# A change to a kernel

A Trainium2 kernel in Tile for eight cores. Each change is traced through the code before it is run; then its result is given, and at the end why.

## The inputs

From the reference program:

~~~python
D_MODEL = 1024
BATCH = 1
SEQ = 128
DEPTH = 1
DEC_BATCH = 1
DEC_SEQ = 1024
PAST_LEN = 128
GRID_W = 64
HEAD_SIZE = 64
D_RWKV = D_MODEL // 2
N_HEADS_RWKV = D_RWKV // HEAD_SIZE
D_CONV = D_MODEL // 2
CONV_WIDTH = 3
LORA_DECAY = 64
LORA_ICLR = 64
D_FF = 2816
N_DIR = 2
N_MOD = 9
N_NORMS = 6
EPS_RMS = 1e-6
EPS_GN = 64e-5
HALF_STEP = 0.5
D_IN = 4 * D_RWKV + 3 * D_CONV + 2 * D_MODEL
kernel_name = "bidir_rwkv7_shortconv_macaron_prefix_dit_step"
_first_inputs = setup_float32
_narrow_inputs = setup_float32
~~~

The reference program's inputs, by name, type and shape, before any split over the cores:

~~~text
x_prompt: bfloat16 [1, 128, 1024]
x_sample: bfloat16 [1, 1024, 1024]
c: bfloat16 [1, 1024]
state_rwkv: bfloat16 [1, 1, 2, 8, 64, 64]
c_ctx: bfloat16 [1024]
w_mod: bfloat16 [1, 1024, 9216]
b_mod: bfloat16 [1, 9216]
norm_g: bfloat16 [1, 6, 1024]
ffn1_w13: bfloat16 [1, 1024, 5632]
ffn1_w2: bfloat16 [1, 2816, 1024]
ffn2_w13: bfloat16 [1, 1024, 5632]
ffn2_w2: bfloat16 [1, 2816, 1024]
w_in: bfloat16 [1, 1024, 5632]
mu_shift: bfloat16 [1, 2, 2, 1024]
decay_w0: bfloat16 [1, 2, 512]
decay_w1: bfloat16 [1, 2, 1024, 64]
decay_w2: bfloat16 [1, 2, 64, 512]
iclr_a0: bfloat16 [1, 2, 512]
iclr_a1: bfloat16 [1, 2, 1024, 64]
iclr_a2: bfloat16 [1, 2, 64, 512]
k_k: bfloat16 [1, 512]
k_a: bfloat16 [1, 512]
r_k: bfloat16 [1, 8, 64]
gn_gain: bfloat16 [1, 512]
gn_bias: bfloat16 [1, 512]
conv_w: bfloat16 [1, 3, 512]
conv_b: bfloat16 [1, 512]
w_branch_a: bfloat16 [1, 512, 1024]
w_branch_b: bfloat16 [1, 512, 1024]
w_out: bfloat16 [1, 1024, 1024]
~~~

## The kernel

This version passes the check below. Parts that the changes do not touch are left out, as marked.

~~~python
import math
from contextlib import ExitStack
import concourse.bass as bass
import concourse.tile as tile
from concourse import mybir
from concourse.libnrt import PhysicalAddress
from concourse.replica_groups import get_dma_mask_from_physical, logical_to_physical_core_id
BF = mybir.dt.bfloat16
F32 = mybir.dt.float32
ACT = mybir.ActivationFunctionType
ALU = mybir.AluOpType
AX = ("core_a", "core_b", "hbm")
GROUPS = [list(range(8))]
NW = 148
NI = 146
# ... lines 16 to 33 left out
def _body(tc, ins, outs, es):
    nc = tc.nc
    V, S, G, T, SP = nc.vector, nc.scalar, nc.gpsimd, nc.tensor, nc.sync
    cp = es.enter_context(tc.tile_pool(name="const", bufs=1))
    wp = es.enter_context(tc.tile_pool(name="wts", bufs=5))
    sp = es.enter_context(tc.tile_pool(name="work", bufs=1))
    rp = es.enter_context(tc.tile_pool(name="rot", bufs=2))
    pa = es.enter_context(tc.tile_pool(name="pacc", bufs=1, space=bass.MemoryType.PSUM))
    pm = es.enter_context(tc.tile_pool(name="pmm", bufs=5, space=bass.MemoryType.PSUM))
    def ctile(shape, dt, name):
        return cp.tile(shape, dt, name=name, tag=name)
    ph = {"p": None, "cm": None}
    def phase(name):
        if ph["cm"] is not None:
# ... lines 48 to 53 left out
    def ptile(shape, dt, name):
        return ph["p"].tile(shape, dt, name=name, tag=ALIAS.get(name, name))
# ... lines 56 to 58 left out
    def mm(shape=(128, 512), dt=F32):
        return pm.tile(list(shape), dt, name="mm", tag="mm")
    phase("ph1")
    pid = SP.partition_id()
# ... lines 63 to 77 left out
    par2r = pid % 2
    peer = (pid + 9 - par2r * 2) % 8
    peerg = (pidg + 9 - (pidg % 2) * 2) % 8
    dq = {"after": None, "n": 0, "free": 1, "hist": []}
    SYNC = mybir.DependencyInfo(mybir.DependencyClass.Sync, mybir.DependencyReason.DATA)
    def wdma(out, in_):
        i = SP.dma_start(out=out, in_=in_)
        dq["n"] += 1
        if dq["n"] > dq["free"] and dq["after"] is not None:
            tc.add_manual_dep(i.ins, dq["after"].ins.name, SYNC, reason="order")
            dq["after"] = None
        if len(dq["hist"]) >= 3:
            tc.add_manual_dep(i.ins, dq["hist"][-3].ins.name, SYNC, reason="order")
        dq["hist"].append(i)
# ... lines 92 to 97 left out
    wm1 = weight(True)
    SP.dma_start(out=craw[0:8, :], in_=ins["c_ctx"].rearrange("(k p) -> k p", p=128))
    S.dma_start(out=craw[8:16, :], in_=ins["c"][0].rearrange("(k p) -> k p", p=128))
    SP.dma_start(out=wm1[:, 0:2048].rearrange("p (k c) -> p k c", k=8), in_=wmd[:, :, bass.ds(pid * 256, 256)])
# ... lines 102 to 106 left out
    SP.dma_start(out=xs[:], in_=xs_d[bass.ds(pid * 128, 128), :])
    S.dma_start(out=xp[2:18, :], in_=xp_d[bass.ds(pida * 16, 16), :])
    S.dma_start(out=xp[0:1, :], in_=xs_d[bass.ds((pida * 128 + 128) % 1024, 1), :])
    SP.dma_start(out=xp[1:2, :], in_=xp_d[bass.ds((pid * 16 + 127) % 128, 1), :])
    S.dma_start(out=xp[18:19, :], in_=xp_d[bass.ds((pida * 16 + 16) % 128, 1), :])
    SP.dma_start(out=xp[19:20, :], in_=xs_d[bass.ds((pid * 128 + 1023) % 1024, 1), :])
# ... lines 113 to 118 left out
    idf = ctile([128, 128], F32, "idf")
    idb = ctile([128, 128], BF, "idb")
    G.memset(idf[:], 1.0)
    G.affine_select(out=idf[:], in_=idf[:], pattern=[[-1, 128]], compare_op=ALU.is_equal, fill=0.0, base=0,
# ... lines 123 to 125 left out
    V.tensor_copy(idb[:], idf[:])
    id64 = ctile([128, 64], BF, "id64")
    V.tensor_copy(id64[0:64, :], idb[0:64, 0:64])
    V.tensor_copy(id64[64:128, :], idb[64:128, 64:128])
    onesb = ctile([128, 128], BF, "onesb")
    V.memset(onesb[:], 1.0 / 1024)
    wz = ctile([128, 512], BF, "wz")
    V.memset(wz[:], 0.0)
    def warm(n):
        ps = mm()
        for _ in range(n):
            T.matmul(ps[:], lhsT=onesb[:], rhs=wz[:], start=True, stop=True)
    eps_rms = ctile([128, 1], F32, "eps_rms")
    V.memset(eps_rms[:], 1e-6)
    one_c = ctile([128, 1], F32, "one_c")
    V.memset(one_c[:], 1.0)
    eps_kk = ctile([128, 1], F32, "eps_kk")
    V.memset(eps_kk[:], 1e-12)
    eps_gn = ctile([128, 1], F32, "eps_gn")
    V.memset(eps_gn[:], 64e-5)
    mtab = ctile([128, 10], F32, "mtab")
    V.memset(mtab[:], 1.0)
    V.memset(mtab[:, 0:1], 0.0)
    V.memset(mtab[:, 8:10], 0.0)
    mask_l = ctile([128, 1], F32, "mask_l")
    mask_r = ctile([128, 1], F32, "mask_r")
    V.tensor_copy(mask_l[:], mtab[:, bass.ds(pidv, 1)])
    V.tensor_copy(mask_r[:], mtab[:, bass.ds(pidv + 1, 1)])
    late = {}
    kc = Consts(tc, nc, ctile, rp, idb, id64)
    t1 = mm((128, 1024), BF)
    T.transpose(t1[:, 0:16], craw[:], idb[0:16, 0:16])
    cT = ctile([128, 2, 8], BF, "cT")
# ... lines 159 to 182 stand in the diff
            (recv,) = cc.sems
            inc = cc.remote_dma_broadcast_einops(out_ap, in_ap, remote_sem=recv, repeat=pat)
            cc.wait_inc(recv, inc, acquire=[out_ap])
    def alltoall(out_ap, in_ap, pat):
        with tc.collective(replica_groups=GROUPS, shared_outs=[out_ap], sems=1) as cc:
# ... lines 188 to 194 stand in the diff
        u = rp.tile([128, 8, 2], F32, name="cu", tag="cu")
        V.tensor_scalar(out=u[:], in0=mod[:, 8 * n:8 * n + 8, :], scalar1=(half if half else 1.0),
                        scalar2=(1.0 if plus else 0.0), op0=ALU.mult, op1=ALU.add)
        V.tensor_tensor(out=t[:], in0=u[:], in1=gap, op=ALU.mult)
        return t
    def bcast(name, src, n, lay, eng):
        t = cp.tile([128, 8, n], BF, name=name, tag={"A7b": "A1b", "S7b": "S1b"}.get(name, name))
        cut = 130 if n == NW else 129
        eng.tensor_copy(t[:, :, 0:cut], src[:, :, 1:2].broadcast_to([128, 8, cut]))
        eng.tensor_copy(t[:, :, cut:n], src[:, :, 0:1].broadcast_to([128, 8, n - cut]))
        return t
    def to_feat(x, xs, xp):
        tx = mm((128, 1024), BF)
        for k in range(8):
            T.transpose(tx[:, 128 * k:128 * k + 128], xs[:, 128 * k:128 * k + 128], idb[:])
        V.tensor_copy(x[:, :, 1:129], tx[:].rearrange("p (k t) -> p k t", t=128))
        tx2 = mm((128, 1024), BF)
        for k in range(8):
            T.transpose(tx2[:, 20 * k:20 * k + 20], xp[:, 128 * k:128 * k + 128], idb[0:20, 0:20])
        v2 = tx2[:, 0:160].rearrange("p (k t) -> p k t", t=20)
        V.tensor_copy(x[:, :, 129:148], v2[:, :, 0:19])
        V.tensor_copy(x[:, :, 0:1], v2[:, :, 19:20])
    xT = wtile([128, 8, NW], BF, "xT")
    to_feat(xT, xs, xp)
    pr2 = ptile([55, 128], BF, "pr2")
    lw = ptile([128, 2, 8, 128], BF, "lw")
    l2 = ctile([64, 2, 2, 64], BF, "l2")
    st_in = ctile([128, 64], BF, "st_in")
# ... lines 223 to 227 left out
    for i, nm in enumerate(["k_k", "k_a", "r_k", "gn_gain", "gn_bias"]):
        src = ins[nm][0] if nm != "r_k" else ins[nm][0, 0]
        small.append((pr2[48 + i:49 + i, :].rearrange("o (h j) -> o h j", h=2),
                      src.unsqueeze(0).unsqueeze(1).broadcast_to([1, 2, 64])))
    small.append((pr2[53:54, :], ins["decay_w0"][0].rearrange("d j -> (d j)").unsqueeze(0)))
    small.append((pr2[54:55, :], ins["iclr_a0"][0].rearrange("d j -> (d j)").unsqueeze(0)))
    for d in range(2):
        small.append((l2[:, 0, d, :], ins["decay_w2"][0, d]))
        small.append((l2[:, 1, d, :], ins["iclr_a2"][0, d]))
    small.append((st_in[:], ins["state_rwkv"][0, 0, :, 0].rearrange("d i j -> (d i) j")))
    for d in range(2):
        small.append((lw[:, d, :, 0:64], ins["decay_w1"][0, d].rearrange("(k p) c -> p k c", p=128)))
        small.append((lw[:, d, :, 64:128], ins["iclr_a1"][0, d].rearrange("(k p) c -> p k c", p=128)))
    def load_small(n):
        for _ in range(n):
            o_, i_ = small.pop(0)
            S.dma_start(out=o_, in_=i_)
    def pair_send(out_ap, in_ap):
        with tc.collective(replica_groups=GROUPS, shared_outs=[out_ap], sems=2) as cc:
            recv, passed = cc.sems
            p_ = cc.remote_sem_update_broadcast(passed).ins
            for arm in tc.SwitchCoreId([mybir.EngineType.Pool], n=128):
                dst = logical_to_physical_core_id(arm.logical ^ 1, arm.node_id_4, trn_type="TRN2")
                pa_ = PhysicalAddress.from_phys(dst, node_id=arm.node_id_4)
                cc.remote_dma(out_ap, in_ap, remote_sem=recv, pid=pa_.pnc, routing_id=pa_.rid,
                              dma_engine_mask=get_dma_mask_from_physical(arm.pa.phys, dst))
            cc.wait_inc(recv, 16, acquire=[out_ap])
            cc.wait_inc(passed, p_.remote_sem_inc(), acquire=[out_ap])
    def root_send(oall, os_):
        both = [t[:] for t in oall]
        with tc.collective(replica_groups=GROUPS, shared_outs=both, sems=5) as cc:
# ... lines 259 to 265 stand in the diff
                            for q in range(8)]
# ... lines 267 to 277 stand in the diff
        rb = rp.tile([128, NW], BF, name="rb", tag="rb", bufs=4)
        S.activation(rb[:, 0:n], std[:, 0:n], ACT.Exp, scale=-0.5)
        return rb
    def ones_mm(ps, sq, n, ks):
        for k in ks:
            T.matmul(ps[:, 0:n], lhsT=onesb[:], rhs=sq[:, k, 0:n], start=(k == 0), stop=(k == 7))
    def norm_steps(n, halves, accs, x, y, Cb, Ab=None, Sb=None, h=None):
        sq = rp.tile([128, 8, NW], BF, name="sq", tag="sq", bufs=1)
        ob = rp.tile([128, 8, NW], BF, name="ob", tag="ob", bufs=1)
        xn = rp.tile([128, 8, NW], BF, name="xn", tag="xn", bufs=1) if h is not None else None
        return [HalfNorm(j, cs, accs, x, y, Cb, Ab, Sb, h, sq, ob, xn) for j, cs in enumerate(halves)]
    class HalfNorm:
        def __init__(self, j, cs, accs, x, y, Cb, Ab, Sb, h, sq, ob, xn):
            self.w = cs[1] - cs[0]
            self.cs = slice(*cs)
            self.acc = accs[j]
            self.x, self.y, self.Cb, self.Ab, self.Sb, self.h = x, y, Cb, Ab, Sb, h
            self.sq, self.ob, self.xn = sq, ob, xn
            self.ps = None
        def bank(self, b):
            w, cs, ms = self.w, self.cs, slice(4 * b, 4 * b + 4)
            av = self.acc[b][:, 0:4 * w].rearrange("p (m t) -> p m t", t=w)
            S.activation(self.sq[:, ms, cs], av, ACT.Square)
            V.tensor_tensor(out=self.ob[:, ms, cs], in0=av, in1=self.Cb[:, ms, cs], op=ALU.mult)
        def ones(self, ks, o=0):
            if self.ps is None:
# ... lines 304 to 309 left out
        def full(self, rb):
            return rb[:, 0:self.w].unsqueeze(1).broadcast_to([128, 8, self.w])
        def res(self, rb=None):
            rb, cs = rb or self.rstd(), self.cs
            V.tensor_tensor(out=self.ob[:, :, cs], in0=self.ob[:, :, cs], in1=self.full(rb), op=ALU.mult)
            V.tensor_tensor(out=self.y[:, :, cs], in0=self.ob[:, :, cs], in1=self.x[:, :, cs], op=ALU.add)
# ... lines 316 to 319 left out
        def sums(self):
            self.ones(range(8), self.w)
            self.rb2 = self.rstd(self.w)
        def last(self, f=None):
            self.sums()
# ... lines 325 to 327 left out
        def fin(self):
            cs = self.cs
            V.tensor_tensor(out=self.xn[:, :, cs], in0=self.xn[:, :, cs], in1=self.full(self.rb2), op=ALU.mult)
            V.tensor_tensor(out=self.h[:, :, cs], in0=self.xn[:, :, cs], in1=self.Sb[:, :, cs], op=ALU.add)
    def out_phase(out, st):
        A, B = st
        for m in range(8):
            out(0, m)
            if m % 4 == 3:
                A.bank(m // 4)
        for m in range(8):
            out(1, m)
            if m == 1:
                A.ones(range(8))
                A.rb = A.rstd()
            if m == 3:
                B.bank(0)
                A.res(A.rb)
        B.bank(1)
        A.pre()
        warm(1)
        B.ones(range(8))
        B.rb = B.rstd()
        warm(1)
        A.sums()
        B.res(B.rb)
        A.fin()
        B.pre()
        warm(4)
# ... lines 357 to 363 stand in the diff
            if m == 5:
                add(0, 0)
                A.bank(0)
        add(0, 1)
        A.bank(1)
        for m in range(8):
            out(1, m)
            if m == 1:
                A.ones(range(8))
                A.res()
# ... lines 374 to 386 stand in the diff
            A.fin()
        B.ones(range(8))
        B.res()
        if B.h is not None:
            B.pre()
    def w13view(w):
        return w[:].rearrange("p (k g c) -> p k g c", k=8, g=2)
    def rowview(w, p=128):
        return w[0:p, :].rearrange("p (f d) -> p f d", f=4)
    def ffn(hs, halves, w13, w2, hooks, lag, split):
        n = halves[1][1]
        a = wtile([128, 2, 11, NW], BF, "ffa")
        tiles = {}
        def tile13(t):
            if t not in tiles:
                nc_ = 256 if t < 5 else 128
                w = weight(True)[:, 0:16 * nc_].rearrange("p (k g c) -> p k g c", k=8, g=2)
                for gu in range(2):
                    wdma(w[:, :, gu, :], w13[:, bass.ds(par2r * 1408 + (gu * 2816 + t * 256), nc_)]
                         .rearrange("(k p) c -> p k c", p=128))
                tiles[t] = w
            return tiles[t]
        whole = (0, n)
# ... lines 410 to 415 left out
        for i, (hf, f, (c0, c1)) in enumerate(seq):
# ... lines 417 to 436 left out
        def outm(hf, j, m, last):
            c0, c1 = halves[j]
            o = (m % 4) * (c1 - c0)
            for f in range(11):
                T.matmul(accs[j][m // 4][:, o:o + c1 - c0], lhsT=w2t[f // 4][:, f % 4, m * 128:m * 128 + 128],
                         rhs=a[:, hf, f, c0:c1], start=(f == 0 and m % 4 == 0), stop=(last and f == 10),
# ... lines 443 to 445 left out
        for j, (c0, c1) in enumerate(halves):
# ... lines 447 to 455 left out
        def add(j, b):
# ... lines 457 to 461 left out
        return accs, lambda j, m: outm(0, j, m, False), add
# ... lines 463 to 465 left out
    def norm1a(x):
        sq = ptile([128, 8, NW], BF, "sqa" if x is xT else "sqb")
        V.tensor_tensor(out=sq[:], in0=x[:], in1=x[:], op=ALU.mult)
        ps = mm()
        ones_mm(ps, sq, NW, range(8))
        return rstd(ps[:, 0:NW], NW)
    def norm1b(x, xn, rb):
        V.tensor_tensor(out=xn[:], in0=x[:], in1=rb[:].unsqueeze(1).broadcast_to([128, 8, NW]), op=ALU.mult)
    def modul1(h1, xn):
        for k in range(8):
            if k < 2:
                V.tensor_scalar(out=h1[:, k, 130:NW], in0=xn[:, k, 130:NW], scalar1=A1[:, k, 0:1],
                                scalar2=mod[:, k, 0:1], op0=ALU.mult, op1=ALU.add)
            else:
                S.activation(h1[:, k, 130:NW], xn[:, k, 130:NW], ACT.Identity, scale=A1[:, k, 0:1], bias=mod[:, k, 0:1])
            V.tensor_scalar(out=h1[:, k, 0:130], in0=xn[:, k, 0:130], scalar1=A1[:, k, 1:2], scalar2=mod[:, k, 1:2],
                            op0=ALU.mult, op1=ALU.add)
    xT2 = rp.tile([128, 8, NW], BF, name="ob", tag="ob", bufs=1)
    to_feat(xT2, xs2, xp2)
    xn1 = rp.tile([128, 8, NW], BF, name="xn", tag="xn", bufs=1)
    warm(4)
    rb1 = norm1a(xT)
    rb2 = norm1a(xT2)
    norm1b(xT, xn1, rb1)
# ... lines 490 to 496 stand in the diff
    modul1(h1, xn1)
    prewarm(ACT.Silu)
    xn2 = ptile([128, 8, NW], BF, "xn2")
    norm1b(xT2, xn2, rb2)
    h1p = ptile([128, 8, NW], BF, "h1p")
    modul1(h1p, xn2)
    kc.late(G)
    def hook_par2():
        t2 = mm((128, 1024), BF)
        T.transpose(t2[:, 0:55], pr2[:], idb[0:55, 0:55])
        late["par2"] = ctile([128, 55], F32, "par2")
        V.tensor_copy(late["par2"][:], t2[:, 0:55])
        par2 = late["par2"]
        late["lwb"], late["lwa"] = ptile([128, 2, 8, 128], BF, "lwb"), ptile([128, 2, 8, 128], BF, "lwa")
        mu = par2[:, 0:32].rearrange("p (d w k) -> p d w k", d=2, w=2)
        for d in range(2):
            for wa in range(2):
                sl = slice(64 * wa, 64 * wa + 64)
                G.tensor_tensor(out=late["lwb"][:, d, :, sl], in0=lw[:, d, :, sl],
                                in1=mu[:, d, wa, :].unsqueeze(2).broadcast_to([128, 8, 64]), op=ALU.mult)
        G.tensor_tensor(out=late["lwa"][:], in0=lw[:], in1=late["lwb"][:], op=ALU.subtract)
    def hook_wm():
        late["wm"] = weight(True)
        SP.dma_start(out=late["wm"][:, 0:3072].rearrange("p (k c) -> p k c", k=8),
# ... lines 521 to 529 stand in the diff
        late["A4b"] = bcast("A4b", A4, NW, 0, G)
        late["S4b"] = bcast("S4b", mod[:, 24:32, :], NW, 0, G)
    def hook_mask():
        for t in (late["A4b"], late["S4b"]):
            for col, m in ((0, mask_l), (130, mask_l), (129, mask_r), (147, mask_r)):
                V.tensor_scalar(out=t[:, :, col], in0=t[:, :, col], scalar1=m[:], scalar2=None, op0=ALU.mult)
    T1 = [(0, 76), (76, 148)]
    T2 = [(0, 74), (74, 146)]
    accs, out_f, add_f = ffn([h1[:], h1p[:]], T1, ins["ffn1_w13"][0], ins["ffn1_w2"][0],
                             {1: lambda: load_small(5), 3: lambda: load_small(5), 5: hook_wm, 7: lambda: load_small(4),
                              9: hook_mod2, 13: hook_par2, 15: hook_recv2, "mid": hook_mask}, 4, False)
    x1 = sp.tile([128, 8, NW], BF, name="x1", tag="x1")
    h = sp.tile([128, 8, NW], BF, name="h", tag="h")
    st = norm_steps(NW, T1, accs, xT[:], x1, late["C2b"], late["A4b"], late["S4b"], h)
    own_phase(out_f, add_f, st)
    par2, lwa, lwb = late["par2"], late["lwa"], late["lwb"]
    zs = wtile([64, 4, NI], BF, "zs")
    def proj_z(j):
        c0, c1 = T2[j]
        wd = c1 - c0
        pz = mm()
        for d in range(2):
            o = 0 if d == 0 else 2
            for k in range(8):
# ... lines 554 to 563 left out
    def in_cols(c0, n=512):
# ... lines 565 to 577 left out
    def proj_kr(ti, j, mid=None):
        c0, c1 = T2[j]
        wd = c1 - c0
        ps = mm()
        for m in range(4):
# ... lines 583 to 585 left out
            if m == 1 and mid is not None:
# ... lines 587 to 592 left out
    proj_kr(1, 0, lambda: (st[1].last(ACT.Tanh), ez()))
# ... lines 594 to 597 left out
    allgather(zr[:].rearrange("p r a n -> p r (a n)"), zs[:].rearrange("p a n -> p (a n)"), "R p f -> S p R f")
# ... lines 599 to 603 left out
    alltoall(qr[0:64].rearrange("p r a n -> p r (a n)"), qk[:].rearrange("p s a n -> p s (a n)"), "R p S f -> S p R f")
    wv = in_cols(1024)
    def proj_v():
# ... lines 607 to 610 left out
        alltoall(qv[0:64], qvs[:], "R p S f -> S p R f")
    wcv = [in_cols(2048), in_cols(2560)]
    facc = [pa.tile([128, 512], F32, name="facc%d" % i, tag="acc%d" % i) for i in range(3)]
    fbank = [0]
    ready = []
    def fgroup(mms, evac):
        b = facc[fbank[0] % 2]
        fbank[0] += 1
        for i, f in enumerate(mms):
            f(b)
            yield
        evac(b)
    def fproj(w, n, lo, evac):
        for g in range(2):
            mms = []
            for m in range(2):
                for k in range(8):
                    def f(b, g=g, m=m, k=k):
                        T.matmul(b[:, m * n:m * n + n], lhsT=w[:, k, (2 * g + m) * 128:(2 * g + m) * 128 + 128],
                                 rhs=h[:, k, lo:lo + n], start=(k == 0), stop=(k == 7))
                    mms.append(f)
            yield from fgroup(mms, lambda b, g=g: evac(g, b[:, 0:2 * n].rearrange("p (m n) -> p m n", n=n)))
    cv = ptile([128, 3, 4, NW], BF, "cv")
    ub = ptile([128, 4, NI], BF, "ub")
# ... lines 635 to 641 stand in the diff
        G.tensor_tensor(out=up[:, :, 0:132].rearrange("p m (r t) -> p m r t", r=2)[:, :, :, 1:65],
                        in0=cv[:, 1, :, 1:129].rearrange("p m (r t) -> p m r t", r=2),
                        in1=cv[:, 2, :, 1:129].rearrange("p m (r t) -> p m r t", r=2), op=ALU.mult)
        G.tensor_tensor(out=up[:, :, 132:150], in0=cv[:, 1, :, 130:148], in1=cv[:, 2, :, 130:148], op=ALU.mult)
        cvo = ptile([128, 4, 148], BF, "cvo")
        cvt = ptile([128, 148], BF, "cvt")
        for m in range(4):
            cw = [par2[:, 32 + 4 * i + m:33 + 4 * i + m] for i in range(3)]
            G.tensor_scalar(out=cvo[:, m, :], in0=up[:, m, 1:149], scalar1=cw[1], scalar2=par2[:, 44 + m:45 + m],
                            op0=ALU.mult, op1=ALU.add)
            for o, c_ in ((0, cw[0]), (2, cw[2])):
                G.tensor_scalar(out=cvt[:], in0=up[:, m, o:o + 148], scalar1=c_, scalar2=None, op0=ALU.mult)
                G.tensor_tensor(out=cvo[:, m, :], in0=cvo[:, m, :], in1=cvt[:], op=ALU.add)
        G.memset(ub[:], 0.0)
        G.tensor_tensor(out=ub[:, :, 0:128].rearrange("p m (r t) -> p m r t", r=2),
                        in0=cv[:, 0, :, 1:129].rearrange("p m (r t) -> p m r t", r=2),
                        in1=cvo[:, :, 0:132].rearrange("p m (r t) -> p m r t", r=2)[:, :, :, 0:64], op=ALU.mult)
        G.tensor_tensor(out=ub[:, :, 130:146], in0=cv[:, 0, :, 131:147], in1=cvo[:, :, 132:148], op=ALU.mult)
    wm3 = []
    def filler():
        for ci in range(3):
            def evc(g, pv, ci=ci):
                S.copy(cv[:, ci, 2 * g:2 * g + 2, :], pv)
            yield from fproj(wcv[ci] if ci < 2 else in_cols(3072), NW, 0, evc)
        w3 = weight()
        ready.append("conv")
        for a in (0, 4):
            wdma(w3[:].rearrange("p (k c) -> p k c", k=8)[:, a:a + 4], wmd[:, a:a + 4, bass.ds(pid * 512 + 5120, 512)])
        mms = []
# ... lines 671 to 686 stand in the diff
                S.activation(sga[:, gi // 2, m0:m0 + 2, :], pv, ACT.Sigmoid)
            yield from fproj(in_cols(3584 + 512 * gi), NI, 1, evb)
        def evg(g, pv):
# ... lines 690 to 700 stand in the diff
            mms = []
            for m in range(2):
                for f in range(4):
                    def fb(b, g=g, m=m, f=f):
                        T.matmul(b[:, m * NI:m * NI + NI], lhsT=wb[:, f, (2 * g + m) * 128:(2 * g + m) * 128 + 128],
                                 rhs=ub[:, f, :], start=(f == 0), stop=(f == 3))
                    mms.append(fb)
            yield from fgroup(mms, lambda b, g=g: V.tensor_tensor(
                out=mB[:, 2 * g:2 * g + 2, :], in0=b[:, 0:2 * NI].rearrange("p (m n) -> p m n", n=NI),
                in1=sga[:, 1, 2 * g:2 * g + 2, :], op=ALU.mult))
        ready.append("gates")
        for gi in (0, 1):
            def eva(g, pv, gi=gi):
                m0 = (gi % 2) * 4 + 2 * g
                S.activation(sga[:, gi // 2, m0:m0 + 2, :], pv, ACT.Sigmoid)
            yield from fproj(in_cols(3584 + 512 * gi), NI, 1, eva)
    fit = filler()
    fcount = [0]
    def fill(n):
        for _ in range(n):
            if "gates" in ready and "open" not in ready:
                return
            if next(fit, "end") == "end":
                return
            fcount[0] += 1
    sc = Scan(tc=tc, nc=nc, par2=par2, zr=zr, qr=qr, qv=qv, l2=l2, idb=idb, id64=id64, eps_kk=eps_kk, eps_gn=eps_gn, mm=mm,
              ctile=ctile, ptile=ptile, rp=rp, k=kc, fill=fill, st_in=st_in, ln_exp=lambda: prewarm(ACT.Ln),
              nf_inv=5, nf_chain=8, nf_rate=4, on_got=lambda i: dq.update(after=i), NI=NI)
    fill(14)
    sc.sw = sc.rates(0)
    sc.aa = sc.rates(1)
    prewarm(ACT.Ln)
    sc.transposed()
    sc.keys()
    sc.decays(proj_v)
    sc.GH = ptile([128, 18, 2, 64], BF, "GH")
    sc.prep()
    while "conv" not in ready:
        fill(1)
    prewarm(ACT.Sigmoid)
# ... lines 741 to 748 stand in the diff
    def all_gates():
        while "gates" not in ready:
            fill(1)
        C5, A7, C8 = coef("C5", 5, 3), coef("A7", 7, 4, plus=True), coef("C8", 8, 5, half=0.5)
        late["C5b"] = bcast("C5b", C5, NI, 0, G)
# ... lines 754 to 762 stand in the diff
    sc.norm(fy)
    prewarm(ACT.Sigmoid)
    yr = wtile([64, 8, NI], BF, "yr")
    alltoall(yr[:], sc.ys[:], "R p S f -> S p R f")
    fill(1000)
    prewarm(ACT.Ln)
    dq["after"] = None
    wa_ = rowview(weight())
    wload(wa_, ins["w_branch_a"][0], 4)
    wo = [rowview(weight()) for _ in range(2)]
    for q in range(2):
        wload(wo[q], ins["w_out"][0, 512 * q:512 * q + 512, :], 4)
    yg = wtile([128, 4, NI], BF, "yg")
    mg = wtile([128, 8, NI], BF, "mg")
    for c0, c1 in T2:
        for p_ in range(2):
            dq["late"] = V.tensor_tensor(out=yg[64 * p_:64 * p_ + 64, :, c0:c1], in0=yr[:, p_:8:2, c0:c1],
                                         in1=sgm[:, p_:8:2, c0:c1], op=ALU.mult)
    for c0, c1 in T2:
        wd = c1 - c0
        for g in range(2):
            ps = mm()
            for m in range(4):
                for f in range(4):
# ... lines 787 to 789 left out
            V.tensor_tensor(out=mg[:, ms, c0:c1], in0=ps[:, 0:4 * wd].rearrange("p (m n) -> p m n", n=wd),
                            in1=sga[:, 0, ms, c0:c1], op=ALU.mult)
            V.tensor_tensor(out=mg[:, ms, c0:c1], in0=mg[:, ms, c0:c1], in1=mB[:, ms, c0:c1], op=ALU.add)
    accs = acc_banks()
    def one_out(j, f, m):
        c0, c1 = T2[j]
        o = (m % 4) * (c1 - c0)
        T.matmul(accs[j][m // 4][:, o:o + c1 - c0], lhsT=wo[f // 4][:, f % 4, m * 128:m * 128 + 128],
                 rhs=mg[:, f, c0:c1], start=(f == 0 and m % 4 == 0), stop=(f == 7), skip_group_check=True)
# ... lines 799 to 807 left out
    st = norm_steps(NI, T2, accs, x1[:, :, 1:147], x2, late["C5b"], late["A7b"], late["S7b"], h3)
    out_phase(out_o, st)
    sfa = wtile([64, 8, 128], BF, "sfa")
    allgather(sfa[:], sc.sf[:].rearrange("p d j -> p (d j)"), "R p f -> S p R f")
# ... lines 812 to 815 left out
    dq["after"] = dq["late"]
# ... lines 817 to 820 left out
    oall = [ptile([T2[a // 2][1] - T2[a // 2][0], 7, 512], BF, "oall%d" % a) for a in range(4)]
    for t in oall:
# ... lines 823 to 825 left out
    st = norm_steps(NI, T2, accs, x2[:], x3, late["C8b"])
    os_ = []
    def finish(j):
        c0, c1 = T2[j]
        for a in range(2):
# ... lines 831 to 835 left out
            os_.append(o)
    own_phase(out_f, add_f, st, lambda: finish(0))
    finish(1)
    root_send(oall, os_)
    for arm in tc.SwitchCoreId([mybir.EngineType.SP], n=128):
        if arm.logical % 8 == 0:
# ... lines 842 to 844 left out
            for a in range(4):
                cs = slice(512 * (a % 2), 512 * (a % 2) + 512)
                if a < 2:
                    SP.dma_start(out=outs[1][0, 0:s0, cs], in_=os_[a][:])
                    SP.dma_start(out=sv[0:s0, :, cs], in_=oall[a][:])
                else:
                    SP.dma_start(out=outs[1][0, s0:128, cs], in_=os_[a][0:s1])
                    SP.dma_start(out=outs[0][0, 0:16, cs], in_=os_[a][e - 16:e])
                    SP.dma_start(out=sv[s0:128, :, cs], in_=oall[a][0:s1])
                    SP.dma_start(out=pv[:, :, cs], in_=oall[a][e - 16:e])
    phase(None)
class Consts:
    HALF = [slice(0, 64), slice(64, 128)]
    def __init__(self, tc, nc, ctile, rp, idb, id64):
        V, G = nc.vector, nc.gpsimd
        I32 = mybir.dt.int32
        self.blk = blk = ctile([128, 128], BF, "blk")
# ... lines 862 to 864 left out
        rowi = ctile([128, 128], I32, "rowi")
        coli = ctile([128, 128], I32, "coli")
        G.iota(coli[:], pattern=[[1, 128]], base=0, channel_multiplier=0)
        G.iota(rowi[:], pattern=[[0, 128]], base=0, channel_multiplier=1)
        self.cm = cm = ctile([128, 2, 2, 128], BF, "cm")
        for d, (o1, o2) in enumerate(((ALU.is_lt, ALU.is_le), (ALU.is_gt, ALU.is_ge))):
            for a, op in enumerate((o1, o2)):
                V.tensor_tensor(out=cm[:, d, a, :], in0=rowi[:], in1=coli[:], op=op)
        V.tensor_tensor(out=cm[:].rearrange("p d a t -> p (d a) t"), in0=cm[:].rearrange("p d a t -> p (d a) t"),
                        in1=blk[:].unsqueeze(1).broadcast_to([128, 4, 128]), op=ALU.mult)
        xo = ctile([128, 128], I32, "xo")
        V.tensor_tensor(out=xo[:], in0=rowi[:], in1=coli[:], op=ALU.bitwise_xor)
        self.xf = ctile([128, 128], F32, "xf")
        V.tensor_copy(self.xf[:], xo[:])
        self.args = ctile, rp, idb, id64
    def late(self, G):
        ctile, rp, idb, id64 = self.args
        cm, blk, xf = self.cm, self.blk, self.xf
        self.ni = ni = ctile([128, 2, 64], BF, "ni")
        for d, sl in enumerate(self.HALF):
            G.tensor_scalar(out=ni[sl, 0, :], in0=cm[sl, d, 0, sl], scalar1=-1.0, scalar2=None, op0=ALU.mult)
            G.tensor_copy(ni[sl, 1, :], cm[sl, d, 1, sl])
        self.lm = lm = ctile([128, 6, 64], BF, "lm")
        low = ctile([128, 64], BF, "low")
        for d, sl in enumerate(self.HALF):
# ... lines 890 to 898 left out
        G.tensor_tensor(out=lm[:, 0, :], in0=lm[:, 0, :], in1=id64[:], op=ALU.add)
        self.cen = cen = ctile([128, 128], BF, "cen")
        self.o64 = o64 = ctile([128, 128], BF, "o64")
        G.tensor_scalar(out=o64[:], in0=blk[:], scalar1=1.0 / 64, scalar2=None, op0=ALU.mult)
        G.tensor_tensor(out=cen[:], in0=idb[:], in1=o64[:], op=ALU.subtract)
class Scan:
# ... lines 905 to 919 left out
    def rates(self, w):
        V, S, G, T = self.eng()
        zr, l2, par2, mm = self.zr, self.l2, self.par2, self.mm
        dst = self.ft("aa" if w else "sw")
        for seg in range(3):
            ps = mm()
            n = 512 if seg < 2 else 128
            for d, sl in enumerate(self.HALF):
# ... lines 928 to 934 left out
        V, T = self.nc.vector, self.nc.tensor
# ... lines 936 to 942 left out
    def keys(self):
        V, qr, par2 = self.nc.vector, self.qr, self.par2
        self.ksq, self.kk0 = ksq, kk0 = self.ft("ksq"), self.ft("kk0")
        self.omk = self.ptile([128, 1], F32, "omk")
        V.tensor_scalar(out=self.omk[:], in0=par2[:, 49:50], scalar1=-1.0, scalar2=1.0, op0=ALU.mult, op1=ALU.add)
# ... lines 948 to 950 left out
        V.tensor_tensor(out=ksq[:], in0=kk0[:], in1=kk0[:], op=ALU.mult)
    def decays(self, proj_v):
        V, S, G, T = self.eng()
        mm, k, aa, par2, qr, swT = self.mm, self.k, self.aa, self.par2, self.qr, self.swT
# ... lines 955 to 964 left out
        V.tensor_scalar(out=kd0[:], in0=aa[:], scalar1=par2[:, 49:50], scalar2=self.omk[:], op0=ALU.mult, op1=ALU.add)
        G.tensor_copy(qr[64:128, :, 0, :], qr[0:64, :, 0, :])
        for p0 in range(0, 9, 2):
            n = min(2, 9 - p0)
            ps = mm()
            for p in range(p0, p0 + n):
                for d, sl in enumerate(self.HALF):
# ... lines 972 to 974 left out
            cc = slice(128 * p0, 128 * (p0 + n))
            S.activation(WW[:, :, cc].rearrange("p a (c t) -> p a c t", t=128), pv, ACT.Exp, scale=-DEC)
            S.activation(Wm[:, cc].rearrange("p (c t) -> p c t", t=128), pv[:, 1], ACT.Exp, scale=DEC)
            V.tensor_tensor(out=Q[:, 1, cc], in0=aa[:, cc], in1=Wm[:, cc], op=ALU.mult)
            V.tensor_tensor(out=kdw[:, cc], in0=kd0[:, cc], in1=Wm[:, cc], op=ALU.mult)
# ... lines 980 to 983 left out
        for cc in cs:
            ps = mm()
            n = cc.stop - cc.start
            T.matmul(ps[:, 0:n], lhsT=k.blk[:], rhs=ksq[:, cc], start=True, stop=True)
            kn = self.rp.tile([128, 448], F32, name="kn", tag="kn", bufs=1)
            S.activation(kn[:, 0:n], ps[:, 0:n], ACT.Ln, bias=self.eps_kk[:])
            S.activation(kr[:, cc], kn[:, 0:n], ACT.Exp, scale=-0.5)
# ... lines 991 to 994 left out
        c0, c1 = self.GRP[g]
        ps = self.mm((128, 1024), BF)
# ... lines 997 to 1001 left out
        c0, c1 = self.GRP[g]
        ps = self.mm()
# ... lines 1004 to 1008 left out
        c0, c1 = self.GRP[g]
# ... lines 1010 to 1016 left out
    def prep(self):
        V, S, G, T = self.eng()
        mm, par2, qv, L, NCH, k = self.mm, self.par2, self.qv, self.L, self.NCH, self.k
# ... lines 1020 to 1034 left out
        V.tensor_tensor(out=Q[:, 0, :], in0=kk0[:], in1=WW[:, 0, :], op=ALU.mult)
        V.tensor_tensor(out=Q[:, 1, :], in0=kk0[:], in1=Q[:, 1, :], op=ALU.mult)
# ... lines 1037 to 1061 left out
        def scaled(g):
            cc = cs[g]
            V.tensor_tensor(out=AR[:, 0:3:2, cc], in0=Q[:, :, cc],
                            in1=kr[:, cc].unsqueeze(1).broadcast_to([128, 2, cc.stop - cc.start]), op=ALU.mult)
        def prod(g, src, dst, onv):
            def f(o, sl, c):
                T.matmul(o, lhsT=src[sl, 64 * c:64 * c + 64], rhs=AR[sl, 0:2, 64 * c:64 * c + 64], start=True, stop=True)
            def ev(b0, b1, pv):
                nib = k.ni[:].unsqueeze(1).broadcast_to([128, b1 - b0, 2, 64])
# ... lines 1071 to 1076 left out
        def x0(g):
# ... lines 1078 to 1081 left out
            V.tensor_tensor(out=self.X[0][:, c0:c1], in0=pv, in1=k.lm[:, 0:1, :].broadcast_to([128, c1 - c0, 64]),
# ... lines 1083 to 1115 left out
    def inverse(self):
        V, S, G, T = self.eng()
# ... lines 1118 to 1121 left out
        def mask(l):
            V.tensor_tensor(out=Am[l % 2][:], in0=Ab[:, :, 0, :],
                            in1=lm[:, l:l + 1, :].broadcast_to([128, self.NCH, 64]), op=ALU.mult)
        mask(1)
        for l in range(1, 6):
# ... lines 1127 to 1135 left out
            for g in range(3):
# ... lines 1137 to 1145 left out
                if l < 5:
# ... lines 1147 to 1149 left out
                    else:
                        V.tensor_tensor(out=x1[:, c0:c1], in0=pv, in1=x0[:, c0:c1], op=ALU.add)
# ... lines 1152 to 1154 left out
                else:
                    V.tensor_tensor(out=z1[:, c0:c1], in0=pv, in1=z0[:, c0:c1], op=ALU.add)
# ... lines 1157 to 1167 left out
    def matrices(self, g):
        V, S, G, T = self.eng()
        RH, Zf, GH = self.RH, self.Zf, self.GH
        n = [0]
        def ev(b0, b1, pv):
            (V.tensor_copy if n[0] == 0 else S.copy)(GH[:, b0:b1], pv)
            n[0] += 1
        self.wide(g, lambda o, sl, c: T.matmul(o, lhsT=Zf[sl, c, :], rhs=RH[sl, c, :, :], start=True, stop=True), ev)
    def matrices2(self, g):
        V, S, G, T = self.eng()
        id64, Bt, Kt, Vt, MT, NN, GH = self.id64, self.Bt, self.Kt, self.Vt, self.MT, self.NN, self.GH
        def half(sl):
            return 0 if sl.start == 0 else 1
        def mf(o, sl, s):
            c = self.chunk(half(sl), s)
            T.matmul(o, lhsT=GH[sl, c, 0, :], rhs=Bt[sl, c, :], start=True, stop=True)
        def nf(o, sl, s):
            c = self.chunk(half(sl), s)
            T.matmul(o, lhsT=Bt[sl, c, :], rhs=GH[sl, c, 1, :], start=True, stop=False)
            T.matmul(o, lhsT=Kt[sl, c, :], rhs=Vt[sl, c, :], start=False, stop=True)
        s0, s1, pv = self.units(g, mf)
        V.tensor_tensor(out=MT[:, s0:s1], in0=pv, in1=id64[:].unsqueeze(1).broadcast_to([128, s1 - s0, 64]), op=ALU.add)
        s0, s1, pv = self.units(g, nf)
        V.tensor_tensor(out=NN[:, s0:s1], in0=pv, in1=self.wcs[:, s0:s1].unsqueeze(2).broadcast_to([128, s1 - s0, 64]),
                        op=ALU.mult)
    def qmat(self, g):
        V, S, G, T = self.eng()
        c0, c1, pv = self.units(g, lambda o, sl, c: T.matmul(o, lhsT=self.GH[sl, c, 0, :], rhs=self.Ab[sl, c, 1, :],
                                                             start=True, stop=True))
        V.tensor_tensor(out=self.QT[:, c0:c1], in0=pv,
                        in1=self.AR[:, 1, 64 * c0:64 * c1].rearrange("p (c t) -> p c t", t=64), op=ALU.add)
    def bonus(self):
        V, S, G, T = self.eng()
        qv, par2, mm = self.qv, self.par2, self.mm
        vh = self.ptile([128, 576], BF, "vh")
        for hf, sl in enumerate(self.HALF):
            G.tensor_copy(vh[sl, 0:512].rearrange("p (r t) -> p r t", t=128), qv[sl, 4 * hf:4 * hf + 4, 0:128])
            G.tensor_copy(vh[sl, 512:576].rearrange("p (r t) -> p r t", t=16), qv[sl, 4 * hf:4 * hf + 4, 130:146])
        rkc = self.ptile([128, 64], BF, "rkc")
        G.tensor_copy(rkc[:], par2[:, 50:51].broadcast_to([128, 64]))
        self.bv = bv = self.ptile([128, 576], F32, "bv")
        for (a, b) in ((0, 512), (512, 576)):
            pb = mm()
            for hf, sl in enumerate(self.HALF):
                t0 = 512 * hf if a == 0 else 1024 + 64 * hf
                T.matmul(pb[sl, 0:b - a], lhsT=rkc[:], rhs=self.rkd[:, t0:t0 + b - a], start=True, stop=True)
            V.tensor_tensor(out=bv[:, a:b], in0=pb[:, 0:b - a], in1=vh[:, a:b], op=ALU.mult)
        G.tensor_scalar(out=bv[:], in0=bv[:], scalar1=par2[:, 52:53], scalar2=None, op0=ALU.add)
        self.ysq = self.ptile([128, 576], BF, "ysq")
        self.lnv = self.ptile([128, 576], F32, "lnv")
        self.yn = self.ptile([128, 576], BF, "yn")
        self.yc = self.ptile([128, 64], F32, "yc")
        self.ys = self.ptile([64, 8, self.NI], BF, "ys")
        G.memset(self.ys[:, :, 128:130], 0.0)
    def chain(self, work, fy):
        V, S, G, T = self.eng()
        mm, MT, NN, k = self.mm, self.MT, self.NN, self.k
        self.Pst = Pst = self.free_z[:, 0:16]
        ps = mm()
# ... lines 1227 to 1230 left out
        for s in range(15):
# ... lines 1232 to 1234 left out
            if s < 14:
                V.scalar_tensor_tensor(out=Pst[:, s + 1, :], in0=ps[:, 0:64], scalar=self.wcs[:, s:s + 1],
                                       in1=NN[:, s, :], op0=ALU.mult, op1=ALU.add)
            else:
                for d, sl in enumerate(self.HALF):
                    V.scalar_tensor_tensor(out=Pal[sl, self.chunk(d, 15), :], in0=ps[sl, 0:64],
                                           scalar=self.wcs[sl, s:s + 1], in1=NN[sl, s, :], op0=ALU.mult, op1=ALU.add)
            if s in work:
                work[s]()
            for a, b in ((0, 8), (8, 11), (11, 15)):
                if s == b - 1:
                    self.gather(a, b)
                if s == b and a:
                    self.y_state(fy, a, b)
            if s < 14:
                self.fill(self.nf_chain)
        self.y_state(fy, 11, 15)
        self.y_state(fy, 15, 16)
    def gather(self, a, b):
        S = self.nc.scalar
# ... lines 1255 to 1257 left out
    def y_state(self, fy, a, b):
        T = self.nc.tensor
        for c in list(range(a, b)) + list(range(16 - b, 16 - a)):
            hf, q = divmod(c, 8)
            T.matmul(fy[self.HALF[hf], 64 * q:64 * q + 64], lhsT=self.Pal[:, c, :], rhs=self.QT[:, c, :], start=False,
                     stop=True, skip_group_check=True)
    def prompt(self):
        V, S, G, T = self.eng()
        mm, MT, NN, QT, k = self.mm, self.MT, self.NN, self.QT, self.k
        ps = mm()
# ... lines 1268 to 1270 left out
        V.scalar_tensor_tensor(out=pf[:], in0=ps[:, 0:64], scalar=self.wcs[:, 17:18], in1=NN[:, 17, :], op0=ALU.mult,
                               op1=ALU.add)
        ps = mm()
        self.y_own(ps, [(hf, 0, 16 + hf) for hf in range(2)])
        for d, sl in enumerate(self.HALF):
# ... lines 1276 to 1281 left out
    def prompt2(self):
        V, S, G, T = self.eng()
        ps = self.mm((128, 1024), BF)
        for sl in self.HALF:
            T.transpose(ps[sl, 0:64], self.pf[sl, :], self.id64[sl, :])
        self.sf = sf = self.ctile([64, 2, 64], BF, "sf")
        for d, sl in enumerate(self.HALF):
# ... lines 1289 to 1293 left out
    def y_own(self, ps, cs):
        T = self.nc.tensor
        Ab, Ak, GH, Vt = self.Ab, self.Ak, self.GH, self.Vt
        for hf, q, c in cs:
            o = ps[self.HALF[hf], 64 * q:64 * q + 64]
            T.matmul(o, lhsT=Vt[:, c, :], rhs=Ak[:, c, 1, :], start=(q == 0), stop=False, skip_group_check=True)
            T.matmul(o, lhsT=GH[:, c, 1, :], rhs=Ab[:, c, 1, :], start=False, stop=False, skip_group_check=True)
    def norm(self, fy):
        V, S, G, T = self.eng()
        mm, k, ysq, lnv, yn, bv, ys, NI = self.mm, self.k, self.ysq, self.lnv, self.yn, self.bv, self.ys, self.NI
# ... lines 1304 to 1307 left out
        for a, b in parts:
            S.activation(ysq[:, a:b], fy[:, a:b], ACT.Square)
        self.fill(8)
        for i, (a, b) in enumerate(parts):
            T.matmul(pv[i][:, 0:256], lhsT=k.o64[:], rhs=ysq[:, a:b], start=True, stop=True)
        self.fill(7)
        for i, (o, n) in enumerate(((0, 320), (320, 256))):
            S.activation(lnv[:, o:o + n], pv[i][:, 0:n], ACT.Ln, bias=self.eps_gn[:])
            S.activation(lnv[:, o:o + n], lnv[:, o:o + n], ACT.Exp, scale=-0.5)
        def out(a, b, t, r0, lo):
            for hf, sl in enumerate(self.HALF):
                V.scalar_tensor_tensor(out=ys[:, 4 * hf + r0:4 * hf + r0 + (b - a) // t, lo:lo + t],
                                       in0=yn[sl, a:b].rearrange("p (r t) -> p r t", t=t), scalar=par2[sl, 51:52],
                                       in1=bv[sl, a:b].rearrange("p (r t) -> p r t", t=t), op0=ALU.mult, op1=ALU.add)
        V.tensor_tensor(out=yn[:, 512:576], in0=self.yc[:], in1=lnv[:, 256:320], op=ALU.mult)
        V.tensor_tensor(out=yn[:, 0:256], in0=fy[:, 0:256], in1=lnv[:, 0:256], op=ALU.mult)
        out(0, 256, 128, 0, 0)
        out(512, 576, 16, 0, 130)
        V.tensor_tensor(out=yn[:, 256:512], in0=fy[:, 256:512], in1=lnv[:, 320:576], op=ALU.mult)
        out(256, 512, 128, 2, 0)
~~~

## The check

Each version is built for the chip and then run in the instruction-level simulator with its race detector on. The run must end, and the outputs must be finite and agree with the reference within bounds. A version can fail by a data race, a semaphore race, a deadlock, NaN or inf, wrong values, a read of memory that it has not written, or a refusal by the build. The simulator fills memory that was never written with NaN and refuses most reads of bytes that still belong to an earlier tile. Tile gives a tile its slot at its first write; tiles of one tag take their slots in the order in which the code first writes them, while other ready work may be reordered; a deadlock over slots is found when the kernel is built. The race detector takes semaphore waits and drains, with what follows from them, as order. Queue order serves between TensorE's matmuls and transposes, except in the row-tile case below; on another engine it does not order a compute instruction's write after an earlier compute instruction's read, whatever the distance. It also counts as data races, when nothing orders them, two engines on one PSUM bank and 32-partition quadrant, reads included; two matmuls from different row tiles of one tiling mode into one bank and quadrant; and two Pool instructions in which different Q7 cores both read or both write the same 16 partitions, the cores being counted from each operand's start partition. A wait on an engine's compute instruction covers its earlier compute instructions. Most reads of SBUF or PSUM bytes last written under another tensor's name are refused, padding included.

## Change 1, to the kernel above

~~~diff
--- before.py
+++ after.py
@@ -159,24 +159,22 @@
     S.activation(cT[:].rearrange("p a b -> p (a b)"), t1[:, 0:16], ACT.Silu)
     par = ctile([128, 120], F32, "par")
     prewarm(ACT.Ln)
-    def mod_send(wm, n, mnl):
+    def mod_mm(ps, wm, q, j, k):
+        T.matmul(ps[:, 2 * j:2 * j + 2], lhsT=wm[:, (k * q + j) * 128:(k * q + j) * 128 + 128], rhs=cT[:, :, k],
+                 start=(k == 0), stop=(k == 7))
+    def mod_send(wm, q):
         mps = mm()
-        for k in range(8):
-            T.matmul(mps[0:2, 0:n], lhsT=cT[:, :, k], rhs=wm[:, k * n:k * n + n], start=(k == 0), stop=(k == 7))
-        ml = ptile([2, 384], F32, "ml")
-        last = V.tensor_copy(ml[:, 0:n], mps[0:2, 0:n])
-        mg = ptile([2, 8, 384], F32, "mgx")
-        allgather(mg[:, :, 0:n], ml[:, 0:n], "R p f -> S p R f")
+        for j in range(q):
+            for k in range(8):
+                mod_mm(mps, wm, q, j, k)
+        ml = ptile([128, 6], F32, "ml")
+        last = V.tensor_copy(ml[:, 0:2 * q], mps[:, 0:2 * q])
+        mg = ptile([128, 8, 2 * q], F32, "mgx%d" % q)
+        allgather(mg[:], ml[:, 0:2 * q], "R p f -> S p R f")
         return mg, last
     mod = ctile([128, 72, 2], F32, "mod")
-    def mod_recv(mg, n, c0):
-        mt2 = mm()
-        q = n // 128
-        for r in range(8):
-            for j in range(q):
-                o = 2 * (r * q + j)
-                T.transpose(mt2[:, o:o + 2], mg[:, r, 128 * j:128 * j + 128], idf[0:2, 0:2])
-        V.tensor_tensor(out=mod[:, c0:c0 + 8 * q, :], in0=mt2[:, 0:16 * q].rearrange("p (j s) -> p j s", s=2),
+    def mod_recv(mg, q, c0):
+        V.tensor_tensor(out=mod[:, c0:c0 + 8 * q, :], in0=mg[:].rearrange("p r (q s) -> p (r q) s", s=2),
                         in1=par[:, 48 + c0:48 + c0 + 8 * q].unsqueeze(2).broadcast_to([128, 8 * q, 2]), op=ALU.add)
     def allgather(out_ap, in_ap, pat):
         with tc.collective(replica_groups=GROUPS, shared_outs=[out_ap], sems=1) as cc:
@@ -188,7 +186,7 @@
             (recv,) = cc.sems
             inc = cc.remote_dma_broadcast_einops(out_ap, in_ap, remote_sem=recv, rearrange=pat)
             cc.wait_inc(recv, inc, acquire=[out_ap])
-    mg1, dq["after"] = mod_send(wm1, 256, 0)
+    mg1, dq["after"] = mod_send(wm1, 2)
     def coef(name, n, g, half=None, plus=None):
         t = ctile([128, 8, 2], F32, name)
         gap = par[:, 8 * g:8 * g + 8].unsqueeze(2).broadcast_to([128, 8, 2])
@@ -259,7 +257,7 @@
             passed = cc.sems[4]
             p_ = cc.remote_sem_update_broadcast(passed).ins
             cc.wait_inc(passed, p_.remote_sem_inc(), acquire=both)
-            for a in range(4):
+            for a, sent in enumerate(((0, 1), (2, 3), (), ())):
                 for arm in tc.SwitchCoreId([mybir.EngineType.Pool], n=128):
                     r = arm.logical % 8
                     phys = [logical_to_physical_core_id(arm.logical - r + q, arm.node_id_4, trn_type="TRN2")
@@ -267,11 +265,12 @@
                     masks = [get_dma_mask_from_physical(p, phys[0]) for p in phys]
                     pa_ = PhysicalAddress.from_phys(phys[0], node_id=arm.node_id_4)
                     total = sum(bin(m).count("1") for m in masks[1:])
-                    if r:
-                        cc.remote_dma(oall[a][:, r - 1, :], os_[a][:], remote_sem=cc.sems[a], pid=pa_.pnc,
+                    if not r:
+                        cc.wait_inc(cc.sems[a], total, acquire=[oall[a][:]])
+                        continue
+                    for b in sent:
+                        cc.remote_dma(oall[b][:, r - 1, :], os_[b][:], remote_sem=cc.sems[b], pid=pa_.pnc,
                                       routing_id=pa_.rid, dma_engine_mask=masks[r])
-                    else:
-                        cc.wait_inc(cc.sems[a], total, acquire=[oall[a][:]])
     def rstd(ps, n):
         std = rp.tile([128, NW], F32, name="std", tag="std")
         S.activation(std[:, 0:n], ps, ACT.Ln, bias=eps_rms[:])
@@ -357,7 +356,7 @@
         B.sums()
         prewarm(ACT.Silu)
         B.fin()
-    def own_phase(out, add, st, at6=None):
+    def own_phase(out, add, st, at5=None):
         A, B = st
         for m in range(8):
             out(0, m)
@@ -374,13 +373,12 @@
                 if A.h is not None:
                     A.pre()
             if m == 5:
+                if at5:
+                    at5()
                 add(1, 0)
                 B.bank(0)
-            if m == 6:
-                if A.h is not None:
-                    A.sums()
-                else:
-                    at6()
+            if m == 6 and A.h is not None:
+                A.sums()
         add(1, 1)
         B.bank(1)
         if A.h is not None:
@@ -490,7 +488,7 @@
     t1 = mm((128, 1024), BF)
     T.transpose(t1[:, 0:120], pr[:], idb[0:120, 0:120])
     V.tensor_copy(par[:], t1[:, 0:120])
-    mod_recv(mg1, 256, 0)
+    mod_recv(mg1, 2, 0)
     warm(3)
     A1 = coef("A1", 1, 0, plus=True)
     h1 = sp.tile([128, 8, NW], BF, name="h1", tag="h")
@@ -521,9 +519,9 @@
                      in_=wmd[:, :, bass.ds(pid * 384 + 2048, 384)])
         load_small(5)
     def hook_mod2():
-        late["mg"], _ = mod_send(late["wm"], 384, 1)
+        late["mg"], _ = mod_send(late["wm"], 3)
     def hook_recv2():
-        mod_recv(late["mg"], 384, 16)
+        mod_recv(late["mg"], 3, 16)
         C2 = coef("C2", 2, 1, half=0.5)
         A4 = coef("A4", 4, 2, plus=True)
         late["C2b"] = bcast("C2b", C2, NW, 0, G)
@@ -635,7 +633,7 @@
     sgm = wtile([64, 8, NI], BF, "sgm")
     sga = wtile([128, 2, 8, NI], BF, "sga")
     mB = wtile([128, 8, NI], BF, "mB")
-    moda = ptile([8, 8, 128], F32, "moda")
+    moda = ptile([128, 8, 8], F32, "moda")
     def conv():
         up = ptile([128, 4, 150], BF, "up")
         G.memset(up[:], 0.0)
@@ -671,16 +669,13 @@
         for j in range(4):
             for k in range(8):
                 def f3(b, j=j, k=k):
-                    T.matmul(b[:, 2 * j:2 * j + 2], lhsT=w3[:, k * 512 + 128 * j:k * 512 + 128 * j + 128],
-                             rhs=cT[:, :, k], start=(k == 0), stop=(k == 7))
+                    mod_mm(b, w3, 4, j, k)
                 mms.append(f3)
         modl = rp.tile([128, 8], F32, name="modl", tag="modl")
-        yield from fgroup(mms, lambda b: V.tensor_copy(modl[:], b[:, 0:8]))
-        modr = ctile([8, 128], F32, "modr")
         def sendm(b):
-            V.tensor_copy(modr[:], b[0:8, 0:128])
-            allgather(moda[:], modr[:], "R p f -> S p R f")
-        yield from fgroup([lambda b: T.transpose(b[0:8, 0:128], modl[:], idf[:])], sendm)
+            V.tensor_copy(modl[:], b[:, 0:8])
+            allgather(moda[:], modl[:], "R p f -> S p R f")
+        yield from fgroup(mms, sendm)
         for gi in (2, 3):
             def evb(g, pv, gi=gi):
                 m0 = (gi % 2) * 4 + 2 * g
@@ -690,11 +685,7 @@
             for p_ in range(2):
                 S.activation(sgm[:, 4 * g + p_:4 * g + 4:2, :], pv[64 * p_:64 * p_ + 64], ACT.Sigmoid)
         yield from fproj(in_cols(1536), NI, 1, evg)
-        def recvm(b):
-            V.tensor_tensor(out=mod[:, 40:72, :], in0=b[:, 0:64].rearrange("p (j s) -> p j s", s=2),
-                            in1=par[:, 88:120].unsqueeze(2).broadcast_to([128, 32, 2]), op=ALU.add)
-        yield from fgroup([lambda b, r=r: T.transpose(b[:, r * 8:r * 8 + 8], moda[:, r, :], idf[0:8, 0:8])
-                           for r in range(8)], recvm)
+        mod_recv(moda, 4, 40)
         wb = rowview(weight())
         wload(wb, ins["w_branch_b"][0], 4)
         for g in range(4):
@@ -741,8 +732,6 @@
     conv()
     sc.inverse()
     sc.matrices(0)
-    sc.matrices(2)
-    sc.bonus()
     sc.matrices2(0)
     fy = facc[2]
     ysamp = [(hf, q, 8 * hf + q) for q in range(8) for hf in range(2)]
@@ -754,9 +743,10 @@
         late["A7b"] = bcast("A7b", A7, NI, 0, G)
         late["S7b"] = bcast("S7b", mod[:, 48:56, :], NI, 0, G)
         late["C8b"] = bcast("C8b", C8, NI, 0, G)
-    work = {0: lambda: sc.matrices(1), 1: lambda: sc.matrices2(1), 2: lambda: sc.matrices2(2), 3: lambda: sc.qmat(2),
-            4: lambda: sc.qmat(0), 5: lambda: sc.qmat(1), 6: sc.prompt, 7: sc.prompt2,
-            8: lambda: sc.y_own(fy, ysamp[:8]), 9: lambda: sc.y_own(fy, ysamp[8:]), 14: all_gates}
+    work = {0: lambda: sc.matrices(1), 1: lambda: sc.matrices2(1), 2: lambda: sc.matrices(2),
+            3: lambda: sc.matrices2(2), 4: lambda: sc.qmat(2), 5: lambda: sc.qmat(0),
+            6: lambda: (sc.qmat(1), sc.bonus()), 7: sc.prompt, 8: sc.prompt2,
+            9: lambda: sc.y_own(fy, ysamp[:8]), 10: lambda: sc.y_own(fy, ysamp[8:]), 14: all_gates}
     sc.chain(work, fy)
     ready.append("open")
     prewarm(ACT.Ln)
~~~

### Trace

1. Hunks in order.
 - `mod_send`/`mod_recv`: modulation matmul turned so features lie on partitions; tags `ml` ([128,6]), `mgx2`, `mgx3`; the transposes through `idf` go.
 - `root_send`: `sent` = (0,1), (2,3), (), (); semaphores `cc.sems[0..3]`.
 - `own_phase`: the hook moves from m == 6 to m == 5, ahead of `add(1, 0)`.
 - Call sites pass q = 2, 3 in place of n = 256, 384.
 - `moda` becomes [128,8,8]; `f3` calls `mod_mm`; `modr` and two transpose groups go; `mod_recv(moda, 4, 40)`.
 - `sc.matrices(2)` and `sc.bonus()` leave the place before `sc.matrices2(0)`; the `work` table is renumbered.

2. Does `mod_mm` index the weights correctly? `wm1` is filled as `(k c)` with k=8 and c=256. With q=2, `(k*q+j)*128` gives 0 at k=0, j=0; 1152 at k=4, j=1, which is 4·256+128; and 1920..2048 at k=7, j=1. For q=3 the pitch is 384 and the last slice ends at 3072; for q=4 it is 512, ending at 4096. The operands are lhsT [128,128], rhs `cT[:, :, k]` [128,2] and out [128,2], so the shapes agree.

3. Do the groups destroy each other in the bank? j is the outer loop, so columns 0:2 finish k=0..7 before columns 2:4 issue `start`. The Trainium skill's PSUM page says such a first matmul clears the written bits of the whole bank over its quadrants, not the data. Group 0 no longer accumulates by then, and its sums stay. The loop order `for j` outside `for k` closes this, in `filler` too.

4. Does the gather carry the right order? `ml[:, 0:2*q]` is [128,2q] and `mg` is [128,8,2q]; "R p f -> S p R f" puts rank r at `mg[:, r, :]`. The view "p r (q s) -> p (r q) s" puts rank r, block j, at r·q+j, the old `o = 2 * (r * q + j)`. For q=4, `mod[:, 40:72]` meets `par[:, 88:120]`. Both inputs of the add are SBUF tiles starting at partition 0. `modl` is written whole by `V.tensor_copy(modl[:], b[:, 0:8])` before it is sent, and `wait_inc(..., acquire=[out_ap])` stands ahead of the add. All these tiles shrink or stay small, so no space sum is needed.

5. Can `root_send` lose a count? Trip a=0: core r≠0 sends buffers 0 and 1 to `cc.sems[0]` and `cc.sems[1]`; core 0 waits for `total` on sems[0]. Trip a=1: buffers 2 and 3 go out; core 0 waits on sems[1]. Trips 2 and 3: the other cores have an empty arm; core 0 waits on sems[2] and sems[3]. Each semaphore still receives one transfer from each of seven cores with `masks[r]`, so `total` is unchanged. The `passed` wait precedes all sends, and the sends wait for nothing on core 0 after it. No count goes missing and no cycle appears.

6. Does the earlier hook read half 0 too soon? In the last `own_phase`, `A.res()` is issued at m == 1 and `finish(0)` at m == 5, later in code order. `os_` receives entries 0 and 1 from `finish(0)` and 2 and 3 from `finish(1)`, both before `root_send`. The body of `finish` is largely left out; the printed order holds. In the first call `at5` is None, and `A.sums()` runs at m == 6 as before.

7. The `work` table, from the back. `prompt` (7) follows `matrices2(2)` (3), `qmat(2)` (4) and `bonus` (6), so `yc` exists. `y_own` at 9 and 10 opens `fy` with `start=(q == 0)`; the first `y_state` comes at s=11 from `if s == b and a` with (8,11). `qmat(0)` and `qmat(1)` at 5 and 6 precede it. This end holds.

8. The front: what does `matrices2(0)` read? `mf` uses `lhsT=GH[sl, c, 0, :]` and `nf` uses `GH[sl, c, 1, :]`, with `c = self.chunk(half(sl), s)`. So s is a step of the chain and c a chunk position, possibly different for the two partition halves. `GH` is written by `matrices(g)` through `GH[:, b0:b1]`, over the chunks of group g.

9. What is `chunk(1, s)`? Its body is left out. `y_state` walks `range(a, b)` and `range(16 - b, 16 - a)`: at (8,11) it does c = 8, 9, 10 and 5, 6, 7, each contracting all 128 partitions, both directions at once. Chunks 5..7 become ready with 8..10 only if the second direction runs in reverse, c = 15−s: its steps 8..10 are chunks 7..5. The last call (15,16) does c = 15 and c = 0, which fits as well. The masks also differ by direction (`is_lt` against `is_gt`) on unflipped positions. So `chunk(1, 0)` is 15.

10. Which group holds chunk 15? `kn` is [128,448], and each piece in `cs` must fit, so 448/64 = 7 chunks is the limit where those pieces are the groups. Three groups over 18 chunks cannot have chunks 0 and 15 together. Sizes 5, 6, 7 would fit: (0,5), (5,11), (11,18). The 11 also appears in the chain's splits. `GRP` itself is left out, but under that split `matrices2(0)` takes s = 0..4: chunks 0..4 on partitions 0..63 and 15..11 on partitions 64..127. Those belong to groups 0 and 2. `matrices2(1)`, s = 5..10, needs chunks 5..10 in both halves, group 1 alone. This explains why the old order ran `matrices(0)` and `matrices(2)` before `matrices2(0)` and left `matrices(1)` until work 0.

11. Run the new order. `sc.matrices(0)` writes `GH[:, 0:5]`. `sc.matrices2(0)` then, for the upper half at s=0, reads `GH[64:128, 15, 0, :]` as weights. The write of chunk 15 is `matrices(2)`, now `work[2]`, issued after chain steps 0 to 2. Could dependency tracking delay the read? No: the later write is ordered after the earlier read, since dependencies follow the order of the code. `sc.GH = ptile([128, 18, 2, 64], ...)` is a declaration only, and no printed line writes those chunks earlier. Lines of `prep` and `inverse` that are left out could use `GH` as scratch, in which case the result would be finite but wrong.

12. Weighing. The gather rewrite, the root sends and the hook close. The fault is the move of `sc.matrices(2)` past `sc.matrices2(0)`: on every schedule the state matrices for steps 0..4 of the reverse direction would use part of `GH` that has no contents yet. The first symptom expected is a read of unwritten bytes, or bytes of an earlier tile, in `GH`. NaN spreading from there, or wrong values if the bytes had been scratch, ranks behind.

Verdict before the run: it reads memory that it has not written, or goes out of bounds (chance of passing: 6 in 100).

### Result

The version read memory that it had not written, or went out of bounds.

~~~text
concourse.bass_interp.WorkerFailure: Worker process crashed during simulation: 1 (exit code 1), 2 (exit code 1), 3 (exit code 1), 4 (exit code 1), 5 (exit code 1), 6 (exit code 1), 7 (exit code 1), 8 (exit code 1)
Worker 1 raised RuntimeError: Attempt to read data for sbuf tensor GH_2202 (id: 166) accessed memory that's potentially conflicting with
- wx_425 (line 75, id: 72)
~~~

## Why change 1 failed

Another version passed the same check. Against the failing version:

~~~diff
--- before.py
+++ after.py
@@ -732,6 +732,7 @@
     conv()
     sc.inverse()
     sc.matrices(0)
+    sc.matrices(2)
     sc.matrices2(0)
     fy = facc[2]
     ysamp = [(hf, q, 8 * hf + q) for q in range(8) for hf in range(2)]
@@ -743,9 +744,9 @@
         late["A7b"] = bcast("A7b", A7, NI, 0, G)
         late["S7b"] = bcast("S7b", mod[:, 48:56, :], NI, 0, G)
         late["C8b"] = bcast("C8b", C8, NI, 0, G)
-    work = {0: lambda: sc.matrices(1), 1: lambda: sc.matrices2(1), 2: lambda: sc.matrices(2),
-            3: lambda: sc.matrices2(2), 4: lambda: sc.qmat(2), 5: lambda: sc.qmat(0),
-            6: lambda: (sc.qmat(1), sc.bonus()), 7: sc.prompt, 8: sc.prompt2,
+    work = {0: lambda: sc.matrices(1), 1: lambda: sc.matrices2(1), 2: lambda: sc.matrices2(2),
+            3: lambda: sc.qmat(2), 4: lambda: sc.qmat(0), 5: lambda: sc.qmat(1), 6: sc.bonus,
+            7: sc.prompt, 8: sc.prompt2,
             9: lambda: sc.y_own(fy, ysamp[:8]), 10: lambda: sc.y_own(fy, ysamp[8:]), 14: all_gates}
     sc.chain(work, fy)
     ready.append("open")
~~~

The change moves `sc.matrices(2)` from before `sc.matrices2(0)` into `work[2]`, run from `sc.chain`.

In `matrices2(g)`, `mf` and `nf` read `GH[sl, c, ...]` with `c = self.chunk(half(sl), s)`, so the two partition halves take different chunks. `y_state` pairs `range(a, b)` with `range(16 - b, 16 - a)`, which points to chunk 15 - s for the second half. The first steps therefore need the highest scan chunks on partitions 64 to 127. In the printed code only `matrices` fills these, through `GH[:, b0:b1]`. On the inferred split that is `matrices(2)`, and the repair agrees: it is the only call that it adds ahead of `sc.matrices2(0)`.

`sc.GH = ptile(...)` writes nothing. The read comes first in the code, so Tile can only order the later write after it. The bytes still belong to the earlier tile, which is the message: `GH_2202` against `wx_425`. The instruction is not named; likely it is the upper-half matmul of `mf` in `matrices2(0)`.

The deciding rule comes from the check and the message: most reads of bytes still owned by an earlier tile are refused.

The repair restores `sc.matrices(2)` before `sc.matrices2(0)` and drops the late call from `work`; `matrices2(2)` and the three `qmat` calls each move up one step, and `bonus` stays at 6. This is a cure. By the code's order a chip would take old `wx` data as matrices and compute a wrong state (not run).

The trace in hindsight. Steps 8 to 11 decided it: `GH` is read through `chunk` before `matrices(2)` writes it. The `chunk` rule and the split (0,5), (5,11), (11,18) were inferred, since `chunk` and `GRP` are left out; the result fits, but does not show the split.

Step 5 is false in "core 0 waits for `total` on sems[0]": `wait_inc` executes nothing by default; core 0's later reads and writes of `oall[a]` wait for the count. The same holds for its waits on sems[1] to sems[3], and the `passed` wait, ahead of the sends in the code, is a declaration too.

Step 7 is false in "`y_own` at 9 and 10 opens `fy`": `ysamp[:8]` holds q = 0 to 3, so every `start=(q == 0)` falls at 9.

The result settles step 11's doubt: nothing had written those bytes as `GH` scratch. Step 6 rested partly on left-out lines of `finish`, step 7 on left-out lines of `prompt`.

To carry over. When a producer call is moved later in a scan with two directions, map the consumer's step index to chunks for each partition half and check that every group it reads is written earlier in the code.
